# A change to a kernel

A Trainium2 kernel in raw Bass. Each change is traced through the code before it is run; then its result is given, and at the end why.

## The inputs

From the reference program:

~~~python
D_MODEL = 1024
BATCH = 1
SEQ = 256
DEPTH = 2
CHUNK = 64
Q_BLOCK = 128
HEAD_DIM = 64
FOX_HEADS = D_MODEL // (2 * HEAD_DIM)
FOX_WIDTH = FOX_HEADS * HEAD_DIM
DIFF_HEADS = D_MODEL // (4 * HEAD_DIM)
DIFF_V_DIM = 2 * HEAD_DIM
DIFF_QK_WIDTH = DIFF_HEADS * 2 * HEAD_DIM
DIFF_OUT = DIFF_HEADS * DIFF_V_DIM
SWA_Q_HEADS = D_MODEL // (2 * HEAD_DIM)
SWA_KV_HEADS = 2
SWA_GROUP = SWA_Q_HEADS // SWA_KV_HEADS
SWA_WINDOW = 128
SWA_CHUNKS = SWA_WINDOW // CHUNK
SWA_Q_WIDTH = SWA_Q_HEADS * HEAD_DIM
SWA_KV_WIDTH = SWA_KV_HEADS * HEAD_DIM
CHK_HEADS = D_MODEL // (2 * HEAD_DIM)
CHK_WIDTH = CHK_HEADS * HEAD_DIM
CHK_LEFT = 8
CHK_BAND = (CHK_LEFT + 1) * CHUNK
CHK_REL_CLIP = 256
EVEN_WIDTHS = (FOX_WIDTH, FOX_WIDTH, FOX_WIDTH, FOX_HEADS, DIFF_QK_WIDTH, DIFF_QK_WIDTH, DIFF_OUT)
EVEN_IN = 3 * FOX_WIDTH + FOX_HEADS + 2 * DIFF_QK_WIDTH + DIFF_OUT
EVEN_OUT = FOX_WIDTH + DIFF_OUT
ODD_IN = SWA_Q_WIDTH + 2 * SWA_KV_WIDTH + 3 * CHK_WIDTH
T5_BUCKETS = 32
def setup_inputs(seed: int = 0) -> dict:
    key = jax.random.key(seed)
    ks = jax.random.split(key, 24)
    n_even = (DEPTH + 1) // 2
    n_odd = DEPTH // 2
    f32 = jnp.float32
    def nrm(k, shape, sc):
        return jax.random.normal(k, shape, f32) * sc
    inv = D_MODEL ** -0.5
    return {
        'x': nrm(ks[0], (BATCH, SEQ, D_MODEL), 1.0),
        'c': nrm(ks[1], (BATCH, D_MODEL), 1.0),
        't5_bias': nrm(ks[2], (T5_BUCKETS, T5_HEADS), 0.5),
        'norm_mix': 1.0 + nrm(ks[3], (DEPTH, D_MODEL), 0.05),
        'norm_ffn': 1.0 + nrm(ks[4], (DEPTH, D_MODEL), 0.05),
        'w_mod': nrm(ks[5], (DEPTH, D_MODEL, 6 * D_MODEL), 0.5 * inv),
        'b_mod': nrm(ks[6], (DEPTH, 6 * D_MODEL), 0.02),
        'even_w_in': nrm(ks[7], (n_even, D_MODEL, EVEN_IN), inv),
        'even_w_out': nrm(ks[8], (n_even, EVEN_OUT, D_MODEL), EVEN_OUT ** -0.5),
        'fox_f_bias': 3.0 + nrm(ks[9], (n_even, FOX_HEADS), 0.5),
        'diff_lambda': nrm(ks[10], (n_even, 4, HEAD_DIM), 0.1),
        'diff_subln': 1.0 + nrm(ks[11], (n_even, DIFF_V_DIM), 0.05),
        'odd_w_in': nrm(ks[12], (n_odd, D_MODEL, ODD_IN), inv),
        'odd_w_out': nrm(ks[13], (n_odd, ODD_OUT, D_MODEL), ODD_OUT ** -0.5),
        'swa_sinks': nrm(ks[14], (n_odd, SWA_Q_HEADS), 0.5),
        'chunk_rel_bias': nrm(ks[15], (n_odd, 2 * CHK_REL_CLIP + 1, CHK_HEADS), 0.5),
        'peer_w_q': nrm(ks[16], (DEPTH, D_MODEL, PEER_HEADS * PEER_DQ), inv),
        'peer_sub_keys': nrm(ks[17], (DEPTH, PEER_HEADS, 2, PEER_NKEYS, PEER_DQ // 2), (PEER_DQ // 2) ** -0.5),
        'peer_u': nrm(ks[18], (DEPTH, PEER_EXPERTS, D_MODEL), inv),
        'peer_v': nrm(ks[19], (DEPTH, PEER_EXPERTS, D_MODEL), 0.25),
        'final_norm': 1.0 + nrm(ks[20], (D_MODEL,), 0.05),
    }
def setup_inputs(seed=0):
    import zlib
    import numpy as np
    out = dict(_drawn_inputs(seed))
    spreads = {}
    factors = {'norm_mix': 4.233,
     'norm_ffn': 4.187,
     'diff_lambda': 3.19,
     'diff_subln': 5.349,
     'swa_sinks': 64.0,
     'chunk_rel_bias': 3.287}
    for name, (base, spread) in spreads.items():
        noise = np.random.default_rng([zlib.crc32(name.encode()), seed]).standard_normal(out[name].shape)
        drawn = base * np.exp(spread * noise) if base else spread * noise
        out[name] = __import__('jax').numpy.asarray(drawn.astype(out[name].dtype))
    for name, factor in factors.items():
        out[name] = (out[name] * factor).astype(out[name].dtype)
    return out
~~~

## The kernel

This version passes the check below. Parts that the changes do not touch are left out, as marked.

~~~python
import math
from contextlib import ExitStack
import numpy as np
import concourse.bass as bass
from concourse import mybir
ALU = mybir.AluOpType
ACT = mybir.ActivationFunctionType
F32 = mybir.dt.float32
F32R = mybir.dt.float32r
U32 = mybir.dt.uint32
AX_X = mybir.AxisListType.X
P = 128
D = 1024
KT = D // P
T = 256
TT = T // P
LAYERS = 2
HD = 64
CHUNK = 64
MAPS = 16
MAPW = 3 * P
PH = 8
TOPK = 16
NKEY = 128
NMOD = 6 * KT
NEG = -1e30
EPS = 1e-6
LAM_INIT = 0.8 - 0.6 * math.exp(-0.3 * 0)
RAWS = 4
# ... lines 30 to 35 stand in the diff
GROUP_AT = 40
PLAIN_HEADS = 5
MIXED_MODS = 16
WQ_RING = 4
WIDE = 4
NCAND = WIDE * TOPK + (TOPK - WIDE) * 4
HALF = D // 2
QK_TILES = (16, 13)
V_WIDTHS = ((512, 512), (512, 128))
Q_TILES = (tuple(range(0, 4)) + tuple(range(8, 12)), tuple(range(0, 4)) + tuple(range(5, 9)))
GATE_COLS = 8
C_ID, C_ONE, C_IOTA = 0, P, 2 * P
C_END = 3 * P
def win_cols(l):
    return QK_TILES[l] * KT * P + sum(V_WIDTHS[l]) * KT + (GATE_COLS * KT if l == 0 else 0)
QK_AT = win_cols(0)
V_AT = QK_AT + 16 * T
BIAS_AT = (V_AT + TT * D, win_cols(1))
# ... lines 54 to 56 left out
WQ_AT = WOUT_AT + KT * D
QS_AT = QK_AT
KEYS_AT = QS_AT + 2 * 2 * T
OUT_AT = KEYS_AT
BIG = P * T
Q_VAL, Q_IDX, Q_TOP, Q_POS, Q_REP, Q_CAND, Q_REP2 = 0, 512, 1024, 1280, 1536, 2048, 2560
# ... lines 63 to 68 stand in the diff
        half = (i % 2) * HD
        if l == 0:
            out.append((i // 2, 4 + i // 2, half, 0) if i < 8 else (8 + (i - 8) // 2, 12 + (i - 8) // 2, half, 1 + (i - 8) // 2))
        else:
            out.append((i // 2, 4, half, i) if i < 8 else (5 + (i - 8) // 2, 9 + (i - 8) // 2, half, i))
    return out
# ... lines 75 to 83 left out
def build(nc, a, out):
    with ExitStack() as ctx:
        def sb(name, shape, dt=F32):
            return ctx.enter_context(nc.sbuf_tensor(name, shape, dt))
        def sem(name):
            return ctx.enter_context(nc.semaphore(name))
        big = sb("big", [P, BIG])
        raw = sb("raw", [P, RAWS, D])
        xT = raw[:, 0:2].rearrange("p a (k t) -> p (a k) t", t=T)
        hT = raw[:, 2:4].rearrange("p a (k t) -> p (a k) t", t=T)
        x_hi = sb("x_hi", [P, KT, T], F32R)
        x_lo = sb("x_lo", [P, KT, T], F32R)
        hi = sb("hi", [P, SPLITS, D], F32R)
        lo = sb("lo", [P, SPLITS, D], F32R)
        a_hi = sb("a_hi", [P, 2, T], F32R)
        a_lo = sb("a_lo", [P, 2, T], F32R)
        wmod_ring = sb("wmod_ring", [P, MODS, D])
        cst = sb("cst", [P, C_END])
        par = sb("par", [P, 640])
        c_all = sb("c_all", [P, D])
# ... lines 104 to 109 stand in the diff
        ident = cst[:, C_ID:C_ID + P]
        ones = cst[:, C_ONE:C_ONE + P]
        iota = cst[:, C_IOTA:C_IOTA + P]
        def selector(h):
            return ident[0:8, h:h + 1].to_broadcast([8, P])
        def b_mod(l):
            return par[:, l * NMOD:(l + 1) * NMOD]
        def gain(n):
            return par[:, 96 + n * KT:96 + (n + 1) * KT]
        f_bias = par[0:8, 136:137]
        subln = par[:, 137:138]
        sinks = par[:, 144:152]
        lam_in = par[:, 152:408].rearrange("p (a b) -> p a b", a=4)
        mod = [par[:, 408 + l * NMOD:408 + (l + 1) * NMOD] for l in range(LAYERS)]
        amp = [[par[:, 504 + (2 * l + n) * KT:504 + (2 * l + n + 1) * KT] for n in range(2)] for l in range(LAYERS)]
        lam = par[:, 536:544]
        subln_s = par[:, 544:545]
        mx = stat[:, 0:32]
        neg = stat[:, 32:64]
        den = stat[:, 64:96]
        rec = stat[:, 96:128]
        snk = stat[:, 128:160]
# ... lines 132 to 137 stand in the diff
        vv = big[:, V_AT:V_AT + TT * D].rearrange("p (m n) -> p m n", m=TT)
        wq = big[:, WQ_AT:WQ_AT + WQ_RING * 2 * D].rearrange("p (h s k n) -> p h s k n", h=WQ_RING, s=2, k=KT)
        qs = big[:, QS_AT:QS_AT + 4 * T].rearrange("p (r s n) -> p r s n", r=2, s=2)
        keys = big[:, KEYS_AT:KEYS_AT + PH * 2 * NKEY].rearrange("p (h s n) -> p h s n", h=PH, s=2)
        wout = big[:, WOUT_AT:WOUT_AT + KT * D].rearrange("p (m k n) -> p m k n", m=KT, k=KT)
        x_store = nc.dram_tensor("x_store", (P, KT * T), F32, kind="Internal").ap()
        s_store = nc.dram_tensor("s_store", (NKEY, P, T), F32, kind="Internal").ap()
        gates = big[:].rearrange("p (j t) -> p j t", j=NKEY)
        yt = big[:, OUT_AT:OUT_AT + TT * D].rearrange("p (t n) -> p t n", t=TT)
        cum, negcum, softp, minz = (work[0:8, n, :] for n in range(4))
        def bias_map(l, n):
            return big[:, BIAS_AT[l] + n * MAPW:BIAS_AT[l] + (n + 1) * MAPW]
        def w_qk(l, m, k):
            return big[:, (m * KT + k) * P:(m * KT + k + 1) * P]
        def w_v(l, part, k):
            at = QK_TILES[l] * D + (V_WIDTHS[l][0] * KT if part else 0) + k * V_WIDTHS[l][part]
            return big[:, at:at + V_WIDTHS[l][part]]
        def w_gate(k):
            at = QK_TILES[0] * D + sum(V_WIDTHS[0]) * KT + k * GATE_COLS
            return big[:, at:at + GATE_COLS]
        def q_area(at, size, **kw):
            names = list(kw)
            v = big[:, at:at + size]
            return v.rearrange("p (" + " ".join(names) + ") -> p " + " ".join(names), **{k: kw[k] for k in names[:-1]}) if names else v
        q_val = q_area(Q_VAL, 512, t=TT, h=PH, s=2, k=TOPK)
        q_idx = q_area(Q_IDX, 512, t=TT, h=PH, s=2, k=TOPK).bitcast(U32)
        q_top = q_area(Q_TOP, 256, t=TT, h=PH, k=TOPK)
        q_pos = q_area(Q_POS, 256, t=TT, h=PH, k=TOPK).bitcast(U32)
        q_rep = q_area(Q_REP, 512, s=2, t=TT, n=NKEY)
        q_cand = q_area(Q_CAND, TT * NCAND, t=TT, n=NCAND)
        q_rep2 = q_area(Q_REP2, TT * NCAND, t=TT, n=NCAND)
        q_key = q_area(Q_KEY, PH * 512, h=PH, s=2, t=TT, n=NKEY)
        q_hot = [q_area(Q_HOT + 2048 * n, 2048, h=PH, k=TOPK, a=TOPK) for n in range(4)]
        q_idf = q_area(Q_IDF, 512, t=TT, h=PH, s=2, k=TOPK)
        q_ab = [q_area(at, 256).bitcast(U32) for at in (Q_A, Q_B, Q_TMP, Q_TMP + 256)]
        q_tmp = [q_area(Q_TMP + 256 * n, 256) for n in (2, 3, 4)]
        q_abf = [q_area(Q_AF, 256, t=TT, n=P), q_area(Q_BF, 256, t=TT, n=P)]
        q_e = q_area(Q_E, 256, t=TT, h=PH, k=TOPK)
        q_g = q_area(Q_G, 256, t=TT, h=PH, k=TOPK)
        const_in = sem("const_in")
        c_in = sem("c_in")
        out_done = sem("out_done")
        win_in = [sem(f"win_in{n}") for n in range(7)]
        bias_in = sem("bias_in")
# ... lines 182 to 188 stand in the diff
        s_in = [sem(f"s_in{n}") for n in range(STAGES)]
        x_stored = sem("x_stored")
        x_back = sem("x_back")
# ... lines 192 to 197 stand in the diff
                 "map_ps", "map_max", "neg_ready", "exp_done", "prob_ready", "pt_ps", "pt_copied", "av_ps", "av_copied",
                 "sub_sq", "sub_ps", "sub_rec", "sub_root", "mix_ready", "y_ps", "x_mixed",
                 "q_ps", "q_copied", "key_ps", "key_copied", "equal_ready", "sel_ready", "gate_max", "gate_exp", "pick_ready", "pick_ps", "pick_copied",
                 "hot_ready", "hot_used", "g_copied", "xh_done", "xl_done", "hi_done", "lo_done", "w_used",
                 "s_gelu", "a_ready", "ah_done", "al_done",
                 "e_copied", "eT_ps", "x_done")
        s = [{n: sem(f"{n}_{l}") for n in names} for l in range(LAYERS)]
        norm_names = ("sq_ready", "ss_ps", "rec_ready", "root_ready", "hat_ready", "h_ready")
        norms = {n: sem(n) for n in norm_names}
        QK_UNITS = [QK_TILES[l] + 2 * TT + (1 if l == 0 else 0) for l in range(LAYERS)]
        def unit_counts(l):
            n = QK_UNITS[l]
            return (n + 1) // 2, n // 2
# ... lines 211 to 231 stand in the diff
                def load_u(j, r):
                    sp.dma_start(raw[:, r], a["u"][l, j]).then_inc(raw_in[r], 16)
                def load_v(j, r):
                    sp.dma_start(raw[:, r], a["v"][l, j]).then_inc(raw_in[r], 16)
                def spill(m, r):
                    sp.wait_ge(s[l]["s_gelu"], m + 1)
                    sp.dma_start(s_store[m], work[:, r]).then_inc(s_out[r], 16)
                def fetch(j, r, round_, wait=True):
                    if wait:
                        sp.wait_ge(s[l]["al_done"], j - 3)
                    sp.wait_ge(s_out[r], 16 * (round_ + 1) + 16 * l * (NKEY // STAGES))
                    sp.dma_start(back[:, r], s_store[j]).then_inc(s_in[r], 16)
                if l == 0:
                    sp.wait_ge(s[0]["mod_tile"], NMOD)
                    for n in range(MIXED_MODS):
                        if n >= MODS:
                            sp.wait_ge(s[1]["mod_tile"], n - MODS + 1)
                        load_mod1(n, n % MODS)
                sp.wait_ge(s[l]["x_mixed"], KT)
                sp.dma_start(x_store, raw[:, 0:2].rearrange("p a n -> p (a n)")).then_inc(x_stored, 16)
                sp.wait_ge(x_stored, 16 * (l + 1))
                sp.wait_ge(norms["hat_ready"], KT * (2 * l + 2))
                for r in range(2):
                    load_u(r, r)
                sp.wait_ge(s[l]["q_ps"], 2 * PH)
                sp.wait_ge(s[l]["xl_done"], 1)
                for r in range(2, 4):
                    load_u(r, r)
                for n in range(4, 8):
                    sp.wait_ge(s[l]["lo_done"], 2 * n - 6)
                    load_u(n, n % 4)
                with sp.Fori(2, NKEY // 4) as i:
                    for r in range(4):
                        sp.wait_ge(s[l]["lo_done"], 8 * i + 2 * r - 6)
                        load_u(4 * i + r, r)
                        spill(4 * i + r - 8, r)
                sp.wait_ge(s[l]["hot_used"], GROUPS)
                for r in range(STAGES):
                    fetch(r, r, 0, False)
                for n in range(NKEY, NKEY + 8):
                    if n >= NKEY + 5:
                        fetch(n - NKEY - 1, (n - 1) % 4, 1)
                    sp.wait_ge(s[l]["lo_done"], 2 * n - 6)
                    load_v(n - NKEY, n % 4)
                    spill(n - 8, n % 4)
                def down_loads(j, i, r):
                    fetch(j - 1, (r - 1) % 4, i - (1 if r == 0 else 0))
                    sp.wait_ge(s[l]["lo_done"], STREAM - 6 + 2 * j)
                    load_v(j, r)
                if l == 0:
                    for r in range(2):
                        load_mod1(MIXED_MODS + r, (MIXED_MODS + r) % 2)
                    with sp.Fori(1, NKEY // 8) as i:
                        for r in range(8):
                            down_loads(8 * i + r, 2 * i + r // 4, r % 4)
                            if r % 4 == 2:
                                sp.wait_ge(s[1]["mod_tile"], 2 * i + r // 4 + MIXED_MODS - 1)
                                load_mod1(2 * i + r // 4 + MIXED_MODS, r // 4)
                else:
                    with sp.Fori(2, NKEY // 4) as i:
# ... lines 292 to 294 left out
                sp.wait_ge(s[l]["lo_done"], 2 * STREAM)
                sp.dma_start(raw[:, 0:2].rearrange("p a n -> p (a n)"), x_store).then_inc(x_back, 16)
            sp.wait_ge(norms["hat_ready"], 5 * KT)
            sp.dma_start(out.rearrange("(k p) t -> p k t", p=P), hT[:]).then_inc(out_done, 16)
            sp.wait_ge(out_done, 16)
        @block.gpsimd
        def _(pool):
            for l in range(LAYERS):
                w = a[f"w_in{l}"]
                q4 = [(4 * D * n, min(4 * D * (n + 1), QK_TILES[l] * D)) for n in range(4)]
                at = QK_TILES[l] * D
# ... lines 306 to 313 stand in the diff
                nb = (5, MAPS)[l] * MAPW
                if l:
                    pool.wait_ge(s[0]["a_ready"], -(-(BIAS_AT[1] + nb) // T))
                pool.dma_start(big[:, BIAS_AT[l]:BIAS_AT[l] + nb], a[f"bias{l}"]).then_inc(bias_in, 16)
                pool.wait_ge(s[l]["qk_ps"], QK_UNITS[l])
                pool.dma_start(big[:, WOUT_AT:WOUT_AT + KT * D], a["w_out"][l]).then_inc(wout_in, 16)
                for h in range(PH):
                    if h == 1:
                        pool.wait_ge(s[l]["map_max"], 2 * MAPS)
                        pool.dma_start(big[:, KEYS_AT:KEYS_AT + 2 * D], a["keys"][l]).then_inc(keys_in, 16)
                    if h >= WQ_RING:
                        pool.wait_ge(s[l]["q_ps"], 2 * (h - WQ_RING) + 2)
                    at = WQ_AT + (h % WQ_RING) * 2 * D
                    pool.dma_start(big[:, at:at + 2 * D], a["w_q"][l, :, h * 2 * D:(h + 1) * 2 * D]).then_inc(wq_in[h % WQ_RING], 16)
                for n in range(8):
# ... lines 329 to 331 left out
                    numbers = q_idf[:, t, c, side, :].unsqueeze(2).to_broadcast([P, 4, TOPK, TOPK])
                    nc.gpsimd.tensor_tensor(q_hot[n // 2][:, c], q_hot[n // 2][:, c], numbers, ALU.mult).then_inc(s[l]["sel_ready"], 1)
        @block.tensor
        def _(pe):
            def mm(o, w, x, start=True, stop=True, free=False):
                return nc.tensor.matmul(o, w, x, start=start, stop=stop, skip_group_check=free)
            def squares(i, k):
                pe.wait_ge(norms["sq_ready"], KT * i + k + 1)
                mm(bank[7 if i % 2 else 0][:, 0:T], ones, work[:, k % 4, :], k == 0, k == KT - 1).then_inc(norms["ss_ps"], 1)
            def project(l):
                for u in range(QK_UNITS[l]):
# ... lines 343 to 346 left out
                    if n < 0:
                        if u % 4 == 0:
                            pe.wait_ge(win_in[u // 4], 16 * (l + 1))
                        for k in range(KT):
                            if u == 0:
                                pe.wait_ge(norms["h_ready"], KT * 2 * l + k + 1)
                            last = mm(o[:, 0:T], w_qk(l, u, k), hT[:, k, :], k == 0, k == KT - 1)
                    elif n < 2 * TT:
                        part, t = n // TT, n % TT
                        pe.wait_ge(win_in[4 + part], 16 * (l + 1))
                        for k in range(KT):
                            last = mm(o[:, 0:V_WIDTHS[l][part]], hT[:, k, t * P:(t + 1) * P], w_v(l, part, k), k == 0, k == KT - 1)
                    else:
                        pe.wait_ge(win_in[6], 16)
                        for k in range(KT):
                            last = mm(o[0:GATE_COLS, 0:T], w_gate(k), hT[:, k, :], k == 0, k == KT - 1)
                    last.then_inc(s[l]["qk_ps"], 1)
            def map_scores(l, i):
# ... lines 365 to 369 left out
                for t in range(TT):
                    w = P * (t + 1)
                    c = o[:, P * t:P * t + w]
                    last = mm(c, qk[at:at + HD, tq, t * P:(t + 1) * P], qk[at:at + HD, tk, 0:w], True, not fox)
                    if fox:
                        mm(c, selector(i), negcum[:, 0:w], False, False)
                        for u in range(t + 1):
                            last = mm(c[:, u * P:(u + 1) * P], cum[:, t * P:(t + 1) * P], selector(i), False, u == t)
                last.then_inc(s[l]["map_ps"], 1)
            def turn(l, n):
# ... lines 380 to 383 left out
                for c in range(3):
                    last = nc.tensor.transpose(bank[4 + n % 2][:, c * P:(c + 1) * P], scores[:, i, c * P:(c + 1) * P], ident)
                last.then_inc(s[l]["pt_ps"], 1)
            def values(l, n):
# ... lines 388 to 393 left out
                last = mm(o[:, P:T], vv[:, 1, col:col + w], pT[:, n % 4, T:MAPW], False, True)
                if at + w == P:
                    last.then_inc(s[l]["av_ps"], 1)
# ... lines 397 to 416 left out
            def mixer_out(l):
# ... lines 418 to 422 left out
                for m in range(KT):
                    if m >= 4:
                        pe.wait_ge(s[l]["x_mixed"], m - 3)
                    for k in range(KT):
                        last = mm(bank[m % 4][:, 0:T], wout[:, m, k, :], hT[:, k, :], k == 0, k == KT - 1)
                    last.then_inc(s[l]["y_ps"], 1)
# ... lines 429 to 432 left out
            def queries(l):
                def sub_scores(h):
# ... lines 435 to 438 left out
                    for side in range(2):
                        for t in range(TT):
                            c = (side * TT + t) * NKEY
                            last = mm(bank[6 + h % 2][:, c:c + NKEY], qs[:, h % 2, side, t * P:(t + 1) * P], keys[:, h, side, :])
                    last.then_inc(s[l]["key_ps"], 1)
                for h in range(PH):
                    pe.wait_ge(wq_in[h % WQ_RING], 16 * (PH // WQ_RING * l + h // WQ_RING + 1))
                    for side in range(2):
# ... lines 447 to 449 left out
                        for k in range(KT):
                            if u == 0:
                                pe.wait_ge(norms["h_ready"], KT * (2 * l + 1) + k + 1)
                            last = mm(bank[u % 4][:, 0:T], wq[:, h % WQ_RING, side, k, :], hT[:, k, :], k == 0, k == KT - 1)
                        last.then_inc(s[l]["q_ps"], 1)
# ... lines 455 to 457 left out
            def picks(l):
# ... lines 459 to 465 left out
                for t in range(TT):
                    last = nc.tensor.transpose(bank[7][:, t * P:(t + 1) * P], q_g[:, t].rearrange("p h k -> p (h k)"), ident)
                last.then_inc(s[l]["pick_ps"], 1)
            def experts(l):
                def up(n, r, wait=True):
# ... lines 471 to 473 left out
                    for h in range(2):
                        pe.wait_ge(s[l]["hi_done"], 2 * n + h + 1)
                        pe.wait_ge(s[l]["lo_done"], 2 * n + h + 1)
                        for k in range(h * KT // 2, (h + 1) * KT // 2):
# ... lines 478 to 480 left out
                            last = mm(o, lo[:, r, c], x_hi[:, k, :], False, k == KT - 1)
                        last.then_inc(s[l]["w_used"], 1)
                def group(g, b, wait=True):
# ... lines 484 to 486 left out
                    for n in range(4):
                        last = mm(bank[b][:, n * P:(n + 1) * P], hot[b % 2][:, 0, n, :], hot[b % 2][:, 1, n, :])
                    last.then_inc(s[l]["hot_used"], 1)
                def down(j, r, first=False, end=False):
                    pe.wait_ge(s[l]["ah_done"], j + 1)
                    pe.wait_ge(s[l]["al_done"], j + 1)
                    for h in range(2):
# ... lines 494 to 496 left out
                        for t in range(TT):
# ... lines 498 to 500 left out
                            last = mm(o, a_lo[:, r, tok], hi[:, r, c], False, end, True)
                        last.then_inc(s[l]["w_used"], 1)
# ... lines 503 to 506 left out
                with pe.Fori(1, GROUP_AT // 2 - 1) as i:
# ... lines 508 to 515 left out
                with pe.Fori(1, GROUPS // 4) as i:
# ... lines 517 to 519 left out
                with pe.Fori((GROUP_AT + GROUPS) // 2, NKEY // 2) as i:
# ... lines 521 to 524 left out
                with pe.Fori(0, NKEY // 2 - 1) as i:
# ... lines 526 to 528 left out
            def expert_out(l):
                pe.wait_ge(s[l]["e_copied"], 4)
                for m in range(KT):
                    for t in range(TT):
                        c = (m % 2) * T + t * P
                        last = nc.tensor.transpose(bank[4 + m // 2][:, c:c + P], yt[:, t, m * P:(m + 1) * P], ident)
# ... lines 535 to 540 stand in the diff
                project(l)
                attend(l)
                if l == 0:
                    pe.wait_ge(s[0]["sub_sq"], 1)
                    for n in range(2):
                        last = mm(bank[n][:, :], ones, big[:, n * 512:(n + 1) * 512])
                    last.then_inc(s[0]["sub_ps"], 1)
# ... lines 548 to 554 left out
        def _(act):
            steps = [0]
            def link(ins):
                steps[0] += 1
                ins.then_inc(act_step, 1)
                act.wait_ge(act_step, steps[0])
            f = nc.scalar.activation
            def norm(i):
                for k in range(KT):
# ... lines 564 to 567 left out
                    f(work[:, k % 4, :], xT[:, k, :], ACT.Square).then_inc(norms["sq_ready"], 1)
                act.wait_ge(norms["rec_ready"], i + 1)
                f(work[:, 1, :], work[:, 0, :], ACT.Sqrt).then_inc(norms["root_ready"], 1)
# ... lines 571 to 575 left out
            def project(l):
                for u in range(0, QK_UNITS[l], 2):
                    act.wait_ge(s[l]["qk_ps"], u + 1)
                    n = u - QK_TILES[l]
                    if n < 0:
                        ins = f(qk[:, u, :], bank[u % 4][:, 0:T], ACT.Copy, scale=HD ** -0.5 if u in Q_TILES[l] else 1.0)
# ... lines 582 to 587 stand in the diff
                        link(f(softp, softp, ACT.Exp, scale=-1.0))
                        ins = f(softp, softp, ACT.Ln, bias=1.0)
                    ins.then_inc(s[l]["qk_act"], 1)
            def exps(l, g):
                act.wait_ge(s[l]["neg_ready"], g + 1)
                for i in range(4 * g, 4 * g + 4):
                    for t in range(TT):
                        c = scores[:, i, P * t:P * t + P * (t + 1)]
                        last = f(c, c, ACT.Exp, bias=neg[:, 2 * i + t:2 * i + t + 1], accum_out=den[:, 2 * i + t:2 * i + t + 1])
                if l == 1 and g < 2:
                    c = snk[:, 8 * g:8 * g + 8]
                    last = f(c, c, ACT.Exp)
                last.then_inc(s[l]["exp_done"], 1)
            def attend(l):
                prods = value_products(l)
                done = 0
                for g in range(6):
                    if g < 4:
                        exps(l, g)
                    if g >= 2:
                        ready = len([1 for v in prods if v[0] < 4 * (g - 1)])
                        for n in range(done, ready):
                            act.wait_ge(s[l]["pt_ps"], n + 1)
                            if n >= 4:
                                act.wait_ge(s[l]["av_ps"], prods[n - 4][3] + 1)
                            f(pT[:, n % 4, :], bank[4 + n % 2][:, 0:MAPW], ACT.Copy).then_inc(s[l]["pt_copied"], 1)
                        done = ready
# ... lines 615 to 624 stand in the diff
                if l == 0:
                    act.wait_ge(s[0]["av_copied"], KT)
                    f(big[:, 0:1024], hT[:, 4:8, :].rearrange("p k t -> p (k t)"), ACT.Square).then_inc(s[0]["sub_sq"], 1)
                    act.wait_ge(s[0]["sub_rec"], 1)
                    f(big[:, 1024:2048], big[:, 0:1024], ACT.Sqrt).then_inc(s[0]["sub_root"], 1)
                norm(2 * l + 1)
                act.wait_ge(norms["h_ready"], KT * (2 * l + 2))
                f(x_hi[:], hT[:], ACT.Copy).then_inc(s[l]["xh_done"], 1)
                def split(n, r, h, round_, wait=True):
# ... lines 634 to 637 left out
                    f(hi[:, r % 2, c], raw[:, r, c], ACT.Copy).then_inc(s[l]["hi_done"], 1)
                def gelu(n, r, round_, wait=True):
# ... lines 640 to 642 left out
                    f(work[:, r, :], bank[4 + r % 2][:, 0:T], ACT.Gelu).then_inc(s[l]["s_gelu"], 1)
# ... lines 644 to 648 left out
                def up_steps(lo, hi):
                    with act.Fori(lo // 4, hi // 4) as i:
                        for r in range(4):
                            up_step(4 * i + r, r, i)
                def copy_gates(g, b):
                    act.wait_ge(s[l]["hot_used"], g + 1)
                    dst = gates[:, :, bass.ds(4 * g, 4)]
                    f(dst, bank[b][:, :].rearrange("p (t j) -> p j t", t=4), ACT.Copy).then_inc(s[l]["g_copied"], 1)
                def split_a(j, r, b, wait=True):
# ... lines 658 to 660 left out
                    f(a_hi[:, r % 2, :], back[:, b, :], ACT.Copy).then_inc(s[l]["ah_done"], 1)
                def copy_keys(h):
                    act.wait_ge(s[l]["key_ps"], h + 1)
                    f(q_key[:, h].rearrange("p s t n -> p (s t n)"), bank[6 + h % 2][:, :], ACT.Copy).then_inc(s[l]["key_copied"], 1)
                for h in range(PH):
                    for side in range(2):
# ... lines 667 to 670 left out
                        f(qs[:, h % 2, side, :], bank[u % 4][:, 0:T], ACT.Copy).then_inc(s[l]["q_copied"], 1)
# ... lines 672 to 681 left out
                f(q_e[:], q_e[:], ACT.Exp).then_inc(s[l]["gate_exp"], 1)
# ... lines 683 to 706 left out
                for n in range(0, 4, 2):
                    act.wait_ge(s[l]["w_used"], 2 * STREAM)
                    f(yt[:, n // 2, 0:512], bank[n][:, :], ACT.Copy).then_inc(s[l]["e_copied"], 1)
            norm(4)
        @block.vector
        def _(dve):
            steps = [0]
            def link(ins):
                steps[0] += 1
                ins.then_inc(dve_step, 1)
                dve.wait_ge(dve_step, steps[0])
            v = nc.vector
            def root(y, m, t):
                link(v.scalar_tensor_tensor(out=t, in0=y, scalar=-0.5, in1=y, op0=ALU.mult, op1=ALU.mult))
                link(v.tensor_tensor(t, t, m, ALU.mult))
                link(v.scalar_tensor_tensor(out=y, in0=t, scalar=1.5, in1=y, op0=ALU.add, op1=ALU.mult))
            def norm_root(i):
                dve.wait_ge(norms["ss_ps"], KT * (i + 1))
                link(v.tensor_scalar(work[:, 2, :], bank[7 if i % 2 else 0][:, 0:T], 1.0 / D, EPS, ALU.mult, ALU.add))
                v.reciprocal(work[:, 0, :], work[:, 2, :]).then_inc(norms["rec_ready"], 1)
                dve.wait_ge(norms["root_ready"], i + 1)
                root(work[:, 1, :], work[:, 2, :], work[:, 3, :])
            def norm_scale(i):
                for k in range(KT):
                    g = gain(4) if i == 4 else amp[i // 2][i % 2]
                    v.scalar_tensor_tensor(out=hT[:, k, :], in0=xT[:, k, :], scalar=g[:, k:k + 1], in1=work[:, 1, :],
# ... lines 733 to 741 stand in the diff
                link(v.tensor_tensor(mod[l][:, lo:hi], mod[l][:, lo:hi], b_mod(l)[:, lo:hi], ALU.add))
                for n in norms:
                    link(v.scalar_tensor_tensor(out=amp[l][n], in0=mod[l][:, (3 * n + 1) * KT:(3 * n + 2) * KT], scalar=1.0,
                                                in1=gain(2 * n + l), op0=ALU.add, op1=ALU.mult))
            def project(l):
                for u in range(1, QK_UNITS[l], 2):
                    dve.wait_ge(s[l]["qk_ps"], u + 1)
                    n = u - QK_TILES[l]
                    if n < 0:
                        ins = v.tensor_scalar(qk[:, u, :], bank[u % 4][:, 0:T], HD ** -0.5 if u in Q_TILES[l] else 1.0, None, ALU.mult)
# ... lines 752 to 757 stand in the diff
                        rest, units, n = NMOD - EARLY, unit_counts(0)[1] - 1, u // 2 - 1
                        if n >= 0:
                            modulate(0, EARLY + rest * n // units, EARLY + rest * (n + 1) // units)
                if l == 0:
                    dve.wait_ge(s[l]["qk_act"], unit_counts(l)[0])
                    link(v.tensor_scalar(minz, bank[(QK_UNITS[l] - 1) % 4][0:8, 0:T], f_bias, 0.0, ALU.add, ALU.min))
                    v.tensor_tensor_scan(cum, minz, softp, 0.0, ALU.add, ALU.subtract).then_inc(s[l]["cum_ready"], 1)
                    dve.wait_ge(s[l]["cum_ready"], 1)
                    v.tensor_scalar(negcum, cum, -1.0, None, ALU.mult).then_inc(s[l]["cum_ready"], 1)
            def maxima(l, g):
                for i in range(4 * g, 4 * g + 4):
                    b = bias_map(l, attention_maps(l)[i][3])
                    dve.wait_ge(s[l]["map_ps"], i + 1)
                    for t in range(TT):
                        c = slice(P * t, P * t + P * (t + 1))
                        v.tensor_tensor_reduce(scores[:, i, c], bank[i % 4][:, c], b[:, c], 1.0, -3e38, ALU.add, ALU.max,
# ... lines 774 to 776 left out
                if l == 1 and g < 2:
                    sk = sinks[:, 4 * g:4 * g + 4].unsqueeze(2).to_broadcast([P, 4, 2])
                    link(v.tensor_tensor(mx[:, c].rearrange("p (a b) -> p a b", b=2), mx[:, c].rearrange("p (a b) -> p a b", b=2), sk, ALU.max))
                    link(v.tensor_tensor(snk[:, c].rearrange("p (a b) -> p a b", b=2), sk, mx[:, c].rearrange("p (a b) -> p a b", b=2), ALU.subtract))
                v.tensor_scalar(neg[:, c], mx[:, c], -1.0, None, ALU.mult).then_inc(s[l]["neg_ready"], 1)
            def normalise(l, g):
                dve.wait_ge(s[l]["exp_done"], g + 1)
                c = slice(8 * g, 8 * g + 8)
                if l == 1 and g < 2:
                    link(v.tensor_tensor(den[:, c], den[:, c], snk[:, c], ALU.add))
                link(v.reciprocal(rec[:, c], den[:, c]))
                if l == 0 and g >= 2:
                    m1 = rec[:, c].rearrange("p (h m t) -> p h m t", h=2, m=2)[:, :, 1, :]
                    link(v.tensor_scalar(m1, m1, lam[:, 7:8], None, ALU.mult))
                    for i in (4 * g, 4 * g + 2):
                        for t in range(TT):
# ... lines 793 to 796 left out
                            last = v.scalar_tensor_tensor(out=scores[:, i, cc], in0=scores[:, i + 1, cc], scalar=r1,
                                                          in1=scores[:, i, cc], op0=ALU.mult, op1=ALU.add)
                else:
                    for i in range(4 * g, 4 * g + 4):
                        for t in range(TT):
                            cc = slice(P * t, P * t + P * (t + 1))
                            last = v.tensor_scalar(scores[:, i, cc], scores[:, i, cc], rec[:, 2 * i + t:2 * i + t + 1], None, ALU.mult)
                last.then_inc(s[l]["prob_ready"], 1)
            def heads_out(l, g):
                lo, hi = [len({p[3] for p in value_products(l) if p[0] < 4 * n}) for n in (g, g + 1)]
                for tile in range(lo, hi):
                    dve.wait_ge(s[l]["av_ps"], tile + 1)
                    v.tensor_copy(hT[:, tile, :], bank[6 + tile % 2][:, 0:T]).then_inc(s[l]["av_copied"], 1)
# ... lines 810 to 823 left out
            def sub_norm():
                dve.wait_ge(s[0]["sub_ps"], 1)
                m, r, y, t = (big[:, 2048:3072], big[:, 0:1024], big[:, 1024:2048], big[:, 3072:4096])
                for n in range(2):
                    last = v.tensor_scalar(m[:, n * 512:(n + 1) * 512], bank[n][:, :], 1.0 / P, EPS, ALU.mult, ALU.add)
                link(last)
                v.reciprocal(r, m).then_inc(s[0]["sub_rec"], 1)
# ... lines 831 to 833 left out
                v.scalar_tensor_tensor(out=o, in0=o, scalar=subln_s, in1=y, op0=ALU.mult, op1=ALU.mult).then_inc(s[0]["mix_ready"], 1)
# ... lines 835 to 859 left out
            def retrieve_head(l, h):
# ... lines 861 to 864 left out
                for lo, hi, n, area in ((0, WIDE, TOPK, q_cand[:, :, 0:edge]), (WIDE, TOPK, 4, q_cand[:, :, edge:NCAND])):
                    ins = v.tensor_tensor(area.rearrange("p t (a b) -> p t a b", b=n),
# ... lines 867 to 872 left out
            def choose(l):
# ... lines 874 to 895 left out
                for n in range(8):
                    t, side, half = n // 4, n // 2 % 2, n % 2
                    c = slice(64 * half, 64 * half + 64)
                    v.tensor_tensor(q_hot[n // 2].rearrange("p h k a -> p (h k) a")[:, c],
                                    q_abf[side][:, t, c].unsqueeze(2).to_broadcast([P, 64, TOPK]),
                                    iota[:, 0:TOPK].unsqueeze(1).to_broadcast([P, 64, TOPK]), ALU.is_equal).then_inc(s[l]["equal_ready"], 1)
# ... lines 902 to 908 left out
            def experts(l):
                def lower(n, r, h):
                    dve.wait_ge(s[l]["hi_done"], 2 * n + h + 1)
                    c = slice(h * HALF, (h + 1) * HALF)
                    v.tensor_tensor(lo[:, r % 2, c], raw[:, r, c], hi[:, r % 2, c].bitcast(F32), ALU.subtract).then_inc(s[l]["lo_done"], 1)
# ... lines 914 to 929 left out
                def next_modulation(n, i, r):
                    dve.wait_ge(wm1_in[r], 16 * (i + 1) + 16 * (MIXED_MODS // MODS + (1 if r < MIXED_MODS % MODS else 0)))
                    v.tensor_tensor_reduce(wmod_ring[:, r, :], wmod_ring[:, r, :], c_all[:], 1.0, 0.0, ALU.mult, ALU.add,
                                           tile_sum[:, r:r + 1]).then_inc(s[1]["mod_tile"], 1)
                    dve.wait_ge(s[1]["mod_tile"], n + 1)
# ... lines 935 to 957 left out
                v.tensor_copy(pick[:, 0:2, :].rearrange("p a b -> p (a b)"), bank[6][:, :]).then_inc(s[l]["pick_copied"], 1)
                v.tensor_copy(pick[:, 2, :], bank[7][:, 0:T]).then_inc(s[l]["pick_copied"], 1)
# ... lines 960 to 989 left out
                if l == 0:
                    with dve.Fori(0, NKEY // 8 - 1) as i:
# ... lines 992 to 994 left out
                    for r in range(8):
                        j = NKEY - 8 + r
                        at = r // 4
                        if r < 7:
                            down_step(j, r % 4, j // 4, (NMOD - 2 + at, NKEY // 8 - 1, at) if r % 4 == 2 else None, r < 6, r < 6)
                else:
                    with dve.Fori(0, NKEY // 4 - 1) as i:
                        for r in range(4):
                            down_step(4 * i + r, r, i)
# ... lines 1004 to 1013 stand in the diff
                                             ALU.mult, ALU.add, lam[:, n:n + 1])
            ins.then_inc(lam_s, 1)
            dve.wait_ge(lam_e, 1)
# ... lines 1017 to 1022 stand in the diff
                    modulate(0, 0, EARLY)
                    finish_modulation(0, 0, EARLY, (0,))
                norm_scale(2 * l)
                project(l)
                if l == 0:
                    finish_modulation(0, EARLY, NMOD, (1,))
                attend(l)
                if l == 0:
                    sub_norm()
                for m in range(KT):
                    dve.wait_ge(s[l]["y_ps"], m + 1)
                    v.scalar_tensor_tensor(out=xT[:, m, :], in0=bank[m % 4][:, 0:T], scalar=mod[l][:, 2 * KT + m:2 * KT + m + 1],
                                           in1=xT[:, m, :], op0=ALU.mult, op1=ALU.add).then_inc(s[l]["x_mixed"], 1)
                    if l == 0:
                        for n in range(2 * m, 2 * m + 2):
                            r = n % MODS
                            dve.wait_ge(wm1_in[r], 16 * (n // MODS + 1))
                            v.tensor_tensor_reduce(wmod_ring[:, r, :], wmod_ring[:, r, :], c_all[:], 1.0, 0.0, ALU.mult, ALU.add,
                                                   mod[1][:, n:n + 1]).then_inc(s[1]["mod_tile"], 1)
# ... lines 1042 to 1046 left out
                if l == 0:
                    dve.wait_ge(s[1]["mod_kept"], NMOD - MIXED_MODS)
                    finish_modulation(1, 0, NMOD, (0, 1))
                for n in range(1, 4, 2):
                    dve.wait_ge(s[l]["w_used"], 2 * STREAM)
                    v.tensor_copy(yt[:, n // 2, 512:1024], bank[n][:, :]).then_inc(s[l]["e_copied"], 1)
                dve.wait_ge(x_back, 16 * (l + 1))
                for m in range(KT):
                    dve.wait_ge(s[l]["eT_ps"], m // 2 + 1)
                    c = (m % 2) * T
                    v.scalar_tensor_tensor(out=xT[:, m, :], in0=bank[4 + m // 2][:, c:c + T], scalar=mod[l][:, 5 * KT + m:5 * KT + m + 1],
                                           in1=xT[:, m, :], op0=ALU.mult, op1=ALU.add).then_inc(s[l]["x_done"], 1)
# ... lines 1059 to 1072 left out
def by_partition(v):
    return v.reshape(-1, P).T
def kernel(**inputs):
# ... lines 1076 to 1081 left out
    arrays = {}
    arrays["x"] = i["x"][0].T.reshape(KT, P, T).transpose(1, 0, 2).reshape(P, -1)
    consts = np.zeros((P, C_END), np.float32)
    consts[:, C_ID:C_ID + P] = np.eye(P)
    consts[:, C_ONE:C_ONE + P] = 1.0
    consts[:, C_IOTA:C_IOTA + P] = r(P)
    arrays["consts"] = consts
    par = np.zeros((P, 408), np.float32)
    for l in range(LAYERS):
        par[:, l * NMOD:(l + 1) * NMOD] = by_partition(i["b_mod"][l])
        par[:, 96 + l * KT:96 + (l + 1) * KT] = by_partition(i["norm_mix"][l])
        par[:, 112 + l * KT:112 + (l + 1) * KT] = by_partition(i["norm_ffn"][l])
    par[:, 128:136] = by_partition(i["final_norm"])
    par[0:8, 136] = i["fox_f_bias"][0]
    par[:, 137] = i["diff_subln"][0]
    order = [m // 2 + 4 * (m % 2) for m in range(8)]
# ... lines 1098 to 1104 stand in the diff
        tiles_of(w, np.concatenate([r(0, 1024), r(1544, 2568)])),
        moving_of(w, r(1024, 1536)), moving_of(w, r(2568, 3080)), moving_of(w, r(1536, 1544))], axis=1)
    w = i["odd_w_in"][0]
    heads = np.concatenate([r(h * HD, (h + 1) * HD) for h in order])
    arrays["w_in1"] = np.concatenate([
        tiles_of(w, np.concatenate([heads, r(512, 640), r(768, 1280), r(1280, 1792)])),
        moving_of(w, r(1792, 2304)), moving_of(w, r(640, 768))], axis=1)
    rows = np.concatenate([heads, r(512, 1024)])
    arrays["w_out"] = np.stack([tiles_of(i["even_w_out"][0], r(D)), tiles_of(i["odd_w_out"][0][rows], r(D))])
# ... lines 1114 to 1116 left out
    arrays["bias0"] = np.concatenate([map_layout(np.zeros((T, T), np.float32), causal)]
                                     + [map_layout(t5[:, :, h], chunked) for h in range(4)], axis=1)
    rel = i["chunk_rel_bias"][0][q - k + 256]
    arrays["bias1"] = np.concatenate([map_layout(t5[:, :, h], windowed) for h in order]
                                     + [map_layout(rel[:, :, h], chunked) for h in range(8)], axis=1)
    arrays["w_q"] = np.stack([tiles_of(i["peer_w_q"][l], r(2 * D)) for l in range(LAYERS)])
    arrays["keys"] = i["peer_sub_keys"].transpose(0, 4, 1, 2, 3).reshape(LAYERS, P, -1)
    arrays["u"] = i["peer_u"].reshape(LAYERS, NKEY, NKEY, KT, P).transpose(0, 2, 4, 3, 1).reshape(LAYERS, NKEY, P, D)
    arrays["v"] = i["peer_v"].reshape(LAYERS, NKEY, NKEY, D).transpose(0, 2, 1, 3)
    nc = bacc.Bacc("TRN2", target_bir_lowering=False, num_devices=1)
    arrays = {f"in_{n}": np.ascontiguousarray(x) for n, x in arrays.items()}
    args = {n[3:]: nc.dram_tensor(n, x.shape, mybir.dt.from_np(x.dtype), kind="ExternalInput").ap() for n, x in arrays.items()}
    out = nc.dram_tensor("out_yT", (D, T), F32, kind="ExternalOutput").ap()
    build(nc, args, out)
    res = run_bass_kernel_spmd(nc, [arrays], core_ids=[0])
    return np.ascontiguousarray(np.asarray(res.results[0]["out_yT"]).T)[None]
~~~

## The check

Each version is built for the chip and then run in the instruction-level simulator with its race detector on. The run must end, and the outputs must be finite and agree with the reference within bounds. A version can fail by a data race, a semaphore race, a deadlock, NaN or inf, wrong values, a read of memory that it has not written, or a refusal by the build. The simulator fills memory that was never written with NaN and refuses most reads of bytes that still belong to an earlier tile.

## Change 1, to the kernel above

~~~diff
--- before.py
+++ after.py
@@ -30,6 +30,8 @@
 SPLITS = 2
 STAGES = 4
 MODS = 3
+FIRST_MODS = 11
+SHARED_MODS = 40
 EARLY = 2 * KT
 STREAM = 2 * NKEY
 GROUPS = T // 4
@@ -63,6 +65,16 @@
 Q_TMP, Q_IDF, Q_A, Q_B, Q_AF, Q_BF, Q_E, Q_G = 3072, 5120, 5632, 5888, 6144, 6400, 7168, 7424
 Q_KEY = WOUT_AT
 Q_HOT = WQ_AT
+def mod_slot(n):
+    if n < FIRST_MODS:
+        return n
+    if n < SHARED_MODS:
+        return (n - FIRST_MODS) % (MODS + TT)
+    return (n - SHARED_MODS) % MODS
+def mod_loads(n):
+    return len([m for m in range(n + 1) if mod_slot(m) == mod_slot(n)])
+def mod_before(n):
+    return max([m for m in range(n) if mod_slot(m) == mod_slot(n)], default=-1)
 def attention_maps(l):
     out = []
     for i in range(MAPS):
@@ -104,6 +116,10 @@
         work = sb("work", [P, 4, T])
         stat = sb("stat", [P, 256])
         pick = wmod_ring[:, 2, 0:3 * T].rearrange("p (a t) -> p a t", a=3)
+        first_mods = [wmod_ring[:, n] for n in range(MODS)]
+        first_mods += [big[:, V_AT + n * D:V_AT + (n + 1) * D] for n in range(TT)]
+        first_mods += [big[:, QK_AT + n * D:QK_AT + (n + 1) * D] for n in range(4)]
+        first_mods += [raw[:, 2 + n] for n in range(2)]
         hot = [x.rearrange("p (a t n) -> p a t n", a=2, n=P) for x in (wmod_ring[:, 0], wmod_ring[:, 1])]
         back = wmod_ring[:, 2].rearrange("p (r t) -> p r t", t=T)
         bank = [ctx.enter_context(nc.psum_tensor(f"bank{i}", [P, 512], F32)) for i in range(8)]
@@ -132,6 +148,7 @@
         gsum = stat[:, 160:176]
         grec = stat[:, 176:192]
         tile_sum = stat[:, 192:194]
+        c8, silu8 = stat[:, 200:208], stat[:, 208:216]
         scores = big[:, S_AT:S_AT + MAPS * MAPW].rearrange("p (m n) -> p m n", m=MAPS)
         pT = big[:, PT_AT:PT_AT + 4 * MAPW].rearrange("p (m n) -> p m n", m=4)
         qk = big[:, QK_AT:QK_AT + 16 * T].rearrange("p (m n) -> p m n", m=16)
@@ -182,7 +199,7 @@
         wout_in = sem("wout_in")
         wq_in = [sem(f"wq_in{n}") for n in range(WQ_RING)]
         keys_in = sem("keys_in")
-        wm_in = [sem(f"wm_in{n}") for n in range(MODS)]
+        wm_in = [sem(f"wm_in{n}") for n in range(FIRST_MODS)]
         wm1_in = [sem(f"wm1_in{n}") for n in range(MODS)]
         raw_in = [sem(f"raw_in{n}") for n in range(RAWS)]
         s_out = [sem(f"s_out{n}") for n in range(STAGES)]
@@ -192,6 +209,9 @@
         dve_step = sem("dve_step")
         act_step = sem("act_step")
         silu_e = sem("silu_e")
+        silu_ready = sem("silu_ready")
+        c_ps = sem("c_ps")
+        c_ready = sem("c_ready")
         lam_e = sem("lam_e")
         lam_s = sem("lam_s")
         names = ("mod_tile", "mod_kept", "qk_ps", "qk_act", "qk_dve", "cum_ready",
@@ -211,21 +231,15 @@
         block = ctx.enter_context(nc.Block())
         @block.sync
         def _(sp):
-            sp.dma_start(c_all[:], a["c"].to_broadcast([P, D])).then_inc(c_in, 16)
-            for name, dst in (("x", raw[:, 0:2].rearrange("p a n -> p (a n)")), ("consts", cst[:]), ("params", par[:, 0:408])):
+            sp.dma_start(c8, a["c"]).then_inc(c_in, 16)
+            for name, dst in (("consts", cst[:]), ("params", par[:, 0:408]), ("x", raw[:, 0:2].rearrange("p a n -> p (a n)"))):
                 sp.dma_start(dst, a[name]).then_inc(const_in, 16)
-            def load_mod(n, r):
-                sp.dma_start(wmod_ring[:, r], a["w_mod"][0, n]).then_inc(wm_in[r], 16)
-            for r in range(MODS):
-                load_mod(r, r)
-            early = -(-EARLY // MODS)
-            for lo, hi in ((1, early), (early, NMOD // MODS)):
-                if lo == early:
-                    sp.wait_ge(s[0]["qk_ps"], 4)
-                with sp.Fori(lo, hi) as i:
-                    for r in range(MODS):
-                        sp.wait_ge(s[0]["mod_tile"], MODS * i + r - (MODS - 1))
-                        load_mod(MODS * i + r, r)
+            for n in range(NMOD):
+                if n == EARLY:
+                    sp.wait_ge(win_in[1], 16)
+                if mod_before(n) >= 0:
+                    sp.wait_ge(s[0]["mod_tile"], mod_before(n) + 1)
+                sp.dma_start(first_mods[mod_slot(n)], a["w_mod"][0, n]).then_inc(wm_in[mod_slot(n)], 16)
             def load_mod1(n, r):
                 sp.dma_start(wmod_ring[:, r], a["w_mod"][1, n]).then_inc(wm1_in[r], 16)
             for l in range(LAYERS):
@@ -306,8 +320,8 @@
                 v0, v1 = at + KT * V_WIDTHS[l][0], at + KT * sum(V_WIDTHS[l])
                 spans = q4 + [(at, v0), (v0, v1), (v1, v1 + GATE_COLS * KT)][:3 if l == 0 else 2]
                 for n, (b, e) in enumerate(spans):
-                    if l == 0 and n == 1:
-                        pool.wait_ge(s[0]["mod_tile"], EARLY - MODS)
+                    if l == 0 and n in (1, 2):
+                        pool.wait_ge(s[0]["mod_tile"], (0, 4, EARLY - 3)[n])
                     if l:
                         pool.wait_ge(s[0]["a_ready"], -(-e // T))
                     pool.dma_start(big[:, b:e], w[:, b:e]).then_inc(win_in[n], 16)
@@ -535,6 +549,11 @@
                     if m % 2:
                         last.then_inc(s[l]["eT_ps"], 1)
             pe.wait_ge(const_in, 48)
+            pe.wait_ge(silu_ready, 1)
+            for k in range(KT):
+                last = mm(bank[1 + k // 4][:, (k % 4) * P:(k % 4 + 1) * P], silu8[:, k:k + 1].to_broadcast([P, P]), ident)
+                if k % 4 == 3:
+                    last.then_inc(c_ps, 1)
             for l in range(LAYERS):
                 for k in range(KT):
                     squares(2 * l, k)
@@ -582,6 +601,8 @@
                     elif n < 2 * TT:
                         part, t = n // TT, n % TT
                         w = V_WIDTHS[l][part]
+                        if l == 0 and n == 0:
+                            act.wait_ge(s[0]["mod_tile"], SHARED_MODS)
                         ins = f(vv[:, t, part * 512:part * 512 + w], bank[u % 4][:, 0:w], ACT.Copy)
                     else:
                         link(f(softp, bank[u % 4][0:8, 0:T], ACT.Abs, bias=f_bias))
@@ -615,10 +636,12 @@
             for l in range(LAYERS):
                 if l == 0:
                     act.wait_ge(c_in, 16)
-                    f(work[:].rearrange("p a b -> p (a b)"), c_all[:], ACT.Exp, scale=-1.0).then_inc(silu_e, 1)
+                    f(silu8, c8, ACT.Exp, scale=-1.0).then_inc(silu_e, 1)
                     act.wait_ge(const_in, 48)
                     act.wait_ge(lam_s, 1)
                     f(lam[:, 2:4], lam[:, 0:2], ACT.Exp).then_inc(lam_e, 1)
+                    act.wait_ge(c_ps, 1)
+                    f(c_all[:, 0:512], bank[1][:, :], ACT.Copy).then_inc(c_ready, 1)
                 norm(2 * l)
                 project(l)
                 attend(l)
@@ -733,9 +756,9 @@
                                            op0=ALU.mult, op1=ALU.mult).then_inc(norms["hat_ready"], 1)
             def modulate(l, lo, hi):
                 for n in range(lo, hi):
-                    r = n % MODS
-                    dve.wait_ge(wm_in[r], 16 * (n // MODS + 1))
-                    v.tensor_tensor_reduce(wmod_ring[:, r, :], wmod_ring[:, r, :], c_all[:], 1.0, 0.0, ALU.mult, ALU.add,
+                    r = mod_slot(n)
+                    dve.wait_ge(wm_in[r], 16 * mod_loads(n))
+                    v.tensor_tensor_reduce(first_mods[r], first_mods[r], c_all[:], 1.0, 0.0, ALU.mult, ALU.add,
                                            mod[l][:, n:n + 1]).then_inc(s[l]["mod_tile"], 1)
             def finish_modulation(l, lo, hi, norms):
                 dve.wait_ge(s[l]["mod_tile"], hi)
@@ -752,6 +775,8 @@
                     else:
                         part, t = n // TT, n % TT
                         w = V_WIDTHS[l][part]
+                        if l == 0 and n == 1:
+                            dve.wait_ge(s[0]["mod_tile"], SHARED_MODS)
                         ins = v.tensor_copy(vv[:, t, part * 512:part * 512 + w], bank[u % 4][:, 0:w])
                     ins.then_inc(s[l]["qk_dve"], 1)
                     if l == 0:
@@ -1004,10 +1029,9 @@
                     for r in range(3):
                         down_step(NKEY - 4 + r, r, NKEY // 4 - 1, None, r < 2, r < 2)
             dve.wait_ge(silu_e, 1)
-            cw = work[:].rearrange("p a b -> p (a b)")
-            link(v.tensor_scalar(cw, cw, 1.0, None, ALU.add))
-            link(v.reciprocal(cw, cw))
-            link(v.tensor_tensor(c_all[:], c_all[:], cw, ALU.mult))
+            link(v.tensor_scalar(silu8, silu8, 1.0, None, ALU.add))
+            link(v.reciprocal(silu8, silu8))
+            v.tensor_tensor(silu8, c8, silu8, ALU.mult).then_inc(silu_ready, 1)
             dve.wait_ge(const_in, 48)
             for n in range(2):
                 ins = v.tensor_tensor_reduce(stat[:, n * HD:(n + 1) * HD], lam_in[:, 2 * n, :], lam_in[:, 2 * n + 1, :], 1.0, 0.0,
@@ -1017,6 +1041,9 @@
             link(v.tensor_tensor(lam[:, 6:7], lam[:, 3:4], lam[:, 2:3], ALU.subtract))
             v.tensor_scalar(lam[:, 7:8], lam[:, 6:7], -LAM_INIT, None, ALU.add)
             link(v.tensor_scalar(subln_s, subln, 1.0 - LAM_INIT, None, ALU.mult))
+            dve.wait_ge(c_ps, 2)
+            v.tensor_copy(c_all[:, 512:1024], bank[2][:, :]).then_inc(c_ready, 1)
+            dve.wait_ge(c_ready, 2)
             for l in range(LAYERS):
                 norm_root(2 * l)
                 if l == 0:
@@ -1098,7 +1125,7 @@
     par[:, 144:152] = i["swa_sinks"][0][order]
     par[:, 152:408] = i["diff_lambda"][0].reshape(1, -1)
     arrays["params"] = par
-    arrays["c"] = i["c"]
+    arrays["c"] = by_partition(i["c"][0])
     arrays["w_mod"] = i["w_mod"].transpose(0, 2, 1).reshape(LAYERS, NMOD, P, D)
     w = i["even_w_in"][0]
     arrays["w_in0"] = np.concatenate([
~~~

### Trace

1. The diff, hunk by hunk.
   - Constants: FIRST_MODS = 11, SHARED_MODS = 40.
   - Helpers: `mod_slot`, `mod_loads`, `mod_before`.
   - `first_mods`: 11 views, made of 3 ring rows, 2 in the V area, 4 in the QK area, and raw[2], raw[3] (also hT).
   - `c8`, `silu8` at stat columns 200:216.
   - `wm_in` grows from 3 to 11. New semaphores: silu_ready, c_ps, c_ready.
   - sync: c goes into c8, the constant loads are reordered, and one unrolled loop issues 48 loads.
   - gpsimd: the waits before spans 1 and 2 are 4 and 13.
   - tensor: eight matmuls into banks 1 and 2.
   - scalar: a wait at the first V unit, Exp on 8 columns, and a copy of bank 1.
   - vector: `modulate` uses slots, a wait is added at unit 17, the silu is smaller, and bank 2 is copied.
   - host: c is given by partition.

2. Addresses. win_cols(0) = 16·1024 + 1024·8 + 64 = 24640, so QK_AT = 24640, V_AT = 28736 and BIAS_AT[0] = 30784. Slots 5 to 8 cover 24640..28736, exactly qk. Slots 3 and 4 cover 28736..30784, exactly vv. The w_in0 spans end at 24640 and bias0 occupies 30784..32704. Neither Pool load touches a slot. big has 32768 columns, so nothing runs out of bounds. stat has 256 columns. lambda scratch uses 0:128 and the named views end at 194, so 200:216 is free among the printed names.

3. Slots. n = 0..10 gives slots 0..10. n = 11..15 gives 0..4, 16 gives 0, 35 gives 4, 38 gives 2, 39 gives 3. n = 40, 41, 42 give 0, 1, 2, and 47 gives 1. `mod_before(11)` = 0, `mod_before(14)` = 3, `mod_before(40)` = 36, `mod_before(42)` = 38, `mod_before(43)` = 40. The load waits for mod_tile ≥ before + 1, and mod_tile is raised by the vector instructions in tile order, so the slot's previous reader is complete. Slots 5 to 10 are loaded once each.

4. Can a `wm_in` wait be met by another load? Tile 40 on slot 0 follows 0, 11, 16, 21, 26, 31, 36, so `mod_loads(40)` = 8 and the wait is 128. The next load in a slot is issued only after the earlier tile's mod_tile, which itself follows the wait on the earlier load. Only one load per slot semaphore is ever in flight, so the Trainium skill's warning about two DMAs sharing a semaphore does not bite.

5. hT in slots 9 and 10. `norm_scale(0)` writes `hT[:, k, :]`. Before it come `modulate(0, 0, EARLY)` and `finish_modulation`, which opens with `dve.wait_ge(s[l]["mod_tile"], hi)`, hi = 16. Tiles 9 and 10 are read and overwritten in place before that value. The later u loads into raw[2], raw[3] come after mod_tile 48. Closed.

6. qk in slots 5 to 8. The first write is by scalar at u = 0 after qk_ps ≥ 1. The tensor engine's first product waits on `norms["h_ready"]`, raised after the mod_tile 16 wait. The chain tile 8 → mod_tile → vector wait → h_ready → qk_ps → scalar is complete. Vector's u = 1 write follows the same wait on its own engine.

7. vv in slots 3 and 4, the tightest overlap. QK_UNITS[0] = 16 + 4 + 1 = 21 and unit_counts = (11, 10), so units = 9 and rest = 32. The schedule is: u = 3 does 16..18, u = 5 does 19..22, u = 7 does 23..25, u = 9 does 26..29, u = 11 does 30..32, u = 13 does 33..36, u = 15 does 37..39, u = 17 does 40..43, u = 19 does 44..47.
   Scalar writes vv at u = 16 (n = 0) after mod_tile ≥ 40, and u = 18 follows. Vector writes at u = 17 (n = 1) after the same value. Tile 39 is the last in a V slot, and its load was awaited by its reader. From 40 on only ring rows are loaded, so no DMA lands in vv after the wait.

8. Does vector's wait for 40 at u = 17 precede its own increments? The 40th increment belongs to tile 39, done at u = 15. Scalar's wait at u = 16 needs vector through u = 15, which needs products up to u = 15 in banks u % 4. The lines with the bank-reuse waits are left out; by that rotation a product needs at most unit u − 4, and none up to 15 needs unit 16. No cycle.

9. Start-up waits across sync, gpsimd and vector. Sync issues tiles 0..10 at once; 11..15 wait for mod_tile 1..5. At n = 16 sync waits `win_in[1]` ≥ 16. Gpsimd issues span 1 after mod_tile 4 and span 2 after 13. Vector reaches 16 with tiles 0..15 alone. Tiles 0..15 need no weight span, so both gates open. The layer 1 increment of win_in[1] comes behind `s[0]["a_ready"]`, far after sync has passed, so the value 16 has one meaning.

10. Removed work. The old Exp and silu used `work` and c_all; both now live in stat. `load_mod`, `early` and `cw` have no printed user left. Layer 1's ring loads still wait for `s[0]["mod_tile"]` ≥ 48. All printed const_in waits ask for 48, the full total, so reordering those DMAs changes nothing.

11. The silu chain. c8 is loaded, scalar waits c_in 16, and Exp(−c8) goes into silu8. Vector waits silu_e, links the add and the reciprocal, then multiplies by c8 and increments silu_ready. Vector reads c8 behind silu_e, itself behind c_in. The result is c/(1+exp(−c)). Every same-engine dependent read has its link wait.

12. Broadcast product. The stationary operand is `silu8[:, k:k + 1].to_broadcast([P, P])`, the moving one ident. A matmul is lhsT.T @ rhs, so out[m, n] = silu8[n, k] on every m. `by_partition` reshapes to (8, 128) and transposes, so silu8[n, k] is silu(c[128k + n]). Columns (k % 4)·128 of banks 1 + k // 4 then reproduce natural order, matching w_mod's last axis. Is a step of 0 legal as weights? `selector(i)` is such an operand in the fox matmul and reads the same fp32 form; its step stays within one partition. Both operands are fp32, so nothing is rounded to a narrower type.

13. PSUM flags. Four products share bank 1, each with start and stop True. By the Trainium skill's PSUM page, a first matmul clears written bits of the bank but not data. No product accumulates, so the earlier columns survive.

14. Bank sharing. c_ps becomes 1 after k = 3, and scalar then reads bank 1 while the tensor engine writes bank 2. Vector waits for 2 and reads bank 2 while squares go to bank 0. The next write to banks 1 and 2 is project u = 1 and 2, behind h_ready, behind vector's `c_ready` ≥ 2, which both copies raise. Matmuls finish in program order, per the skill's tensor page, so c_ps on the last of four is sound.

15. c_all. Scalar writes 0:512 and vector 512:1024. Vector waits c_ready 2 before the first `modulate`, and the total is exactly 2. Scalar's first wait list is c_in, const_in, lam_s, c_ps. Vector gives silu_ready and lam_s before it waits on lam_e and c_ps, and the tensor engine needs only const_in and silu_ready. No cycle.

16. Build limits. Semaphores: 42 single ones before, 96 per-layer, 6 norm, plus 8 + 3 new = 155 of the 256 on the core, of which some are reserved. SBUF gains nothing, since every new view lies in an existing tensor.

17. Weighing. No fault was found. The riskiest new access is the V area used as tile slots during projection; `act.wait_ge(s[0]["mod_tile"], SHARED_MODS)` and its vector twin close it, and the schedule supplies 40 increments in time. What remains open lies in lines left out, such as further users of stat. The forecast is a pass.

Verdict before the run: it passes the check (chance of passing: 91 in 100).

### Result

The version passed the check. It also gave the right result on a Trainium2 chip.

## Why change 1 passed

A near version deadlocked:

~~~text
DeadlockException: Deadlock detected!
simulate(): machine quiescent with 30 timeline(s) still parked — deadlock:
  core 0 I-1114: parked on SemWait { wait: SyncWait { sync_type: semaphore, id: 156, ant_name: Some("qk_act_0"), wait_mode: sem_ge_imm, wait_value: Some(9), wait_reg: None }, receive_overhead_ns: 12 }
  core 0 I-135: parked on SemWait { wait: SyncWait { sync_type: semaphore, id: 153, ant_name: Some("mod_tile_0"), wait_mode: sem_ge_imm, wait_value: Some(42), wait_reg: None }, receive_overhead_ns: 0 }
[cut]
~~~

From that version to this one:

~~~diff
--- before.py
+++ after.py
@@ -32,5 +32,5 @@
 MODS = 3
 FIRST_MODS = 11
-SHARED_MODS = 41
+SHARED_MODS = 40
 EARLY = 2 * KT
 STREAM = 2 * NKEY
~~~

The easiest place to break is the pair of new waits `dve.wait_ge(s[0]["mod_tile"], SHARED_MODS)` and its scalar twin. Vector raises `mod_tile` itself, and during projection it does so after its copy in each odd unit from u = 3 on.

With rest 32 and units 9, `modulate` has finished tiles 0..39 at the end of u = 15, so `mod_tile` is exactly 40. Tiles 40..43 come in u = 17, after the wait. `SHARED_MODS = 40` is therefore the largest value vector can satisfy at that point. It is also enough for the data: tile 39 is in slot 3, the last use of a V slot, and tiles from 40 on use ring rows only.

With 41 in the near version, tile 40 would go to slot 4. Vector would wait at u = 17 for an increment that it makes later in the same unit, and scalar would wait at u = 16 likewise. The message fits. `qk_act_0` ≥ 9 is the copy of u = 16, the ninth scalar unit; the parked instruction is likely the tensor engine's product for u = 20 reusing bank 0. `mod_tile_0` ≥ 42 is likely sync before tile 44, since `mod_before(44)` is 41 there. The rule comes from the code: an in-order engine cannot wait for its own later increment.

The trace in hindsight. The forecast was right. Step 8 decided it: it placed "The 40th increment" at tile 39 in u = 15, ahead of vector's wait at u = 17, and step 7 had laid out the schedule and the V slots. Step 8 rested on left-out bank-reuse lines; the message's `qk_act_0` wait of 9 agrees with its rotation. Step 17 left other users of stat open; the simulator pass leaves no fault seen there, and the chip gave the right result too. The trace did not say that the margin is zero, which the near version shows.

To carry over. When a buffer lent to a stream is guarded by a wait on a count that the waiting engine raises itself, compute how many increments precede that wait in its own program order and compare with both the threshold and the last tile that uses the buffer.
